# Two-layer transformer: pooling mixer, attention with bias, gated FFNs, final norm

A Trainium2 kernel in Tile, and a series of changes to it. Each change is traced through the code, then its result is given.

The kernel keeps activations transposed, features on the 128 partitions and tokens on the free dimension, and forms nearly every product from float32r high and low parts that `split_w`, `split` and `unit` make on ScalarE and on VectorE or GpSimd. Layer 0 works on three token chunks of 348, 348 and 344, with `psA` (2 slots of two banks), which holds the gate and up products of `phase_a`, and `psB` (4 slots of one bank). Python generators such as `phase_a`, `norm_gen` and `final_rstd` are advanced by `drain`, `weave` and explicit `next` calls, which fixes the order in which instructions are written. The framework derives every semaphore from the recorded reads and writes and gives a tile its slot at its first write. The last stretch of `layer1` runs under `tc.manual_schedule`, where PE, ScalarE, VectorE and GpSimd keep the written order.

## The inputs

The reference program's inputs, by name, type and shape:

~~~text
x: float32 [1, 1024, 1024]
meta_tokens: float32 [16, 1024]
rel_bias: float32 [32, 8]
mix_norm_g: float32 [2, 1024]
ffn_norm_g: float32 [2, 1024]
pool_w: float32 [1, 4, 256, 256]
pool_scale: float32 [1, 1024]
attn_w_qkv: float32 [1, 1024, 3072]
attn_w_o: float32 [1, 1024, 1024]
lambda_q1: float32 [1, 64]
lambda_k1: float32 [1, 64]
lambda_q2: float32 [1, 64]
lambda_k2: float32 [1, 64]
subln_g: float32 [1, 128]
ffn_w_gate: float32 [2, 1024, 2816]
ffn_w_up: float32 [2, 1024, 2816]
ffn_w_down: float32 [2, 2816, 1024]
final_norm_g: float32 [1024]
~~~

## The kernel

This version passes the check below. Parts that the changes do not touch are left out, as marked.

~~~python
import math
from contextlib import ExitStack, nullcontext
import numpy as np
import concourse.bass as bass
import concourse.tile as tile
from concourse import mybir
F32 = mybir.dt.float32
F32R = mybir.dt.float32r
AF = mybir.ActivationFunctionType
ALU = mybir.AluOpType
AX = mybir.AxisListType
P = 128
D = 1024
KT = D // P
N_META = 16
SEQ = 1024
L = SEQ + N_META
F = 2816
FT = F // P
NH = 8
HD = 64
WC = (348, 348, 344)
C0 = (0, 348, 696)
NCH = 3
WMAX = 348
XW = 384
HALO = 16
BANDW = P + HALO
ZPAD = 164
NWARM = 12
HOLD = 5
START = "s0 s2 m0 s4 t1 m1 h1 g00 q0 s6 l1 t0 q1 g01 m2 h0 m3 o p1 a0 q2 q3 a1 a2 l0 p0 t2 n g10 g11 x h2 r l2 p2"
FINLAG = (0, 14, 7)
LASTPOOL = 3
PAIRS = {1: 0, 3: 2, 5: 4, 7: 6}
OUTS = ({0: 0, 2: 1, 4: 3, 6: 5, 7: 7}, PAIRS, PAIRS)
JOB = 6
NPRE = 3
EARLY = 4
HALF = 512
OFF1 = {1: 0, 2: 512, 0: 768}
W1 = {1: 512, 2: 256, 0: 256}
NT = 6
NRING = 5
PLAN = [1, 0, 1, 2, 1, 0, 2, 13]
PLANB = [4, 3, 2, 6, 0, 3, 2, 1]
# ... lines 47 to 50 left out
KB = 116
NKB = 9
NBUCK = 32
MAXDIST = 128
EPS = 1e-6
NEG = -1e30
LAMBDA_INIT = 0.8 - 0.6 * math.exp(-0.3 * 1)
BW = 240
NU = BW + P - 1
VCOLS = {"mix0": 0, "ffn0": 8, "mix1": 16, "ffn1": 24, "fin": 32, "pscale": 40, "subg": 48}
PACE = {1: (1, 0.75, 1, 1, 0.7), 2: (4, 1, 1, 1.5, 0.7)}
ORD = {getattr(mybir.EngineType, n) for n in ("PE","Activation","DVE","Pool",)}
def kblocks(n):
    return [(b, min(KB, L - b * KB)) for b in range(-(-n // KB))]
def drain(*gens):
    gens = list(gens)
    while gens:
        for g in list(gens):
            if next(g, gens) is gens:
                gens.remove(g)
def fill(gen, n):
    for _ in range(n):
        next(gen, None)
def weave(main, side):
    debt = 0.0
    for lead in side:
        debt += lead or 0.0
        while debt >= 1.0:
            next(main, None)
            debt -= 1.0
def seq(*gens):
    for g in gens:
        yield from g
class Trunk:
    def __init__(self, ctx, tc, ap):
        self.ctx, self.tc, self.nc, self.ap = ctx, tc, tc.nc, ap
        nc = self.nc
        self.const = ctx.enter_context(tc.tile_pool(name="const", bufs=1))
        self.xnp = ctx.enter_context(tc.tile_pool(name="xnp", bufs=6))
        self.wk = ctx.enter_context(ExitStack())
        self.wp = self.wk.enter_context(tc.tile_pool(name="wp", bufs=4))
        self.keep = self.wk.enter_context(tc.tile_pool(name="keep", bufs=1))
        self.tw = WMAX
        self.nd = 0
        self.psA = ctx.enter_context(tc.tile_pool(name="psA", bufs=2, space=bass.MemoryType.PSUM))
        self.psB = ctx.enter_context(tc.tile_pool(name="psB", bufs=4, space=bass.MemoryType.PSUM))
        c = self.const
        self.ident = c.tile([P, P], F32, name="ident")
        self.ones = c.tile([P, P], F32, name="ones")
        self.vec = c.tile([P, 49], F32, name="vec")
        self.eps = c.tile([P, 1], F32, name="eps")
        self.flip = c.tile([P, P], F32, name="flip")
# ... lines 103 to 105 left out
        self.pre = {0: {"w": {}}}
    def gcol(self, nm, k):
        o = VCOLS[nm] + k
        return self.vec[:, o : o + 1]
    def psb(self, nm):
        return self.psB.tile([P, 512], F32, tag="b", name=nm)
    def psa(self, nm):
        return self.psA.tile([P, 2, 512], F32, tag="a", name=nm)
    def slot(self, i, dt, nm):
        return self.keep.tile([P, 3 * WMAX], dt, tag=f"d{i}", name=nm)
    def small(self, dt, nm):
        return self.keep.tile([P, WMAX], dt, tag="ah", bufs=7, name=nm)
    def fetch_w(self, src, pool, nm, tag, raw=None):
        if raw is None:
            raw = self.wp.tile([P, D], F32, tag="raw", bufs=2, name=f"raw_{nm}")
        self.nc.sync.dma_start(raw, src)
        return raw, pool, nm, tag
    def split_w(self, raw, pool, nm, tag, eng=None, pieces=1):
        nc = self.nc
        eng = eng or nc.vector
        if pool is self.keep:
            wh, wl = (self.slot(2 * self.nd + i, F32R, f"{nm}_{s}")[:, :D] for i, s in enumerate("hl"))
            self.nd = (self.nd + 1) % 4
        else:
            wh = pool.tile([P, D], F32R, tag=f"{tag}h", name=f"{nm}_h")
            wl = pool.tile([P, D], F32R, tag=f"{tag}l", name=f"{nm}_l")
        nc.scalar.copy(wh, raw)
        step = D // pieces
        for o in range(0, D, step):
            sl = slice(o, o + step)
            eng.tensor_tensor(wl[:, sl], raw[:, sl], wh[:, sl].bitcast(F32), op=ALU.subtract)
        return wh, wl
    def load_w(self, src, pool, nm, tag, eng=None, pieces=1):
        return self.split_w(*self.fetch_w(src, pool, nm, tag), eng, pieces)
    def mm3(self, out, w, x, first, last, skip=False):
# ... lines 141 to 146 left out
    def rstd_gen(self, out, h, a, b, nm, lag=9, wide=False, ys=None, extra=None):
        nc = self.nc
        w = b - a
        acc = self.tp.tile([P, self.tw], F32, tag="acc", bufs=3, name=f"acc_{nm}")
        terms = [acc]
        if ys:
            nc.scalar.activation(self.warm, next(ys)[:, 0:1].bitcast(F32), AF.Sqrt, bias=self.eps, scale=0.0)
        late = []
        for k in range(KT):
            if ys:
                next(ys)
                next(extra)
                if late:
                    late.pop()()
            sq = self.tp.tile([P, self.tw], F32, tag="sq", bufs=4, name=f"sq_{nm}_{k}")
            nc.scalar.activation(sq[:, :w], h[:, k, a:b], AF.Square)
            if ys and k == LASTPOOL + 1:
                acc = self.tp.tile([P, self.tw], F32, tag="acc", bufs=3, name=f"acc2_{nm}")
                terms.append(acc)
                n = 0
            elif ys and k == KT - 1:
                terms.append(sq)
            elif k:
                eng = nc.vector if (ys and k > LASTPOOL) or (w > WMAX and k % 2) else nc.gpsimd
                def add(eng=eng, acc=acc, x=(acc if n else prev), sq=sq):
                    eng.tensor_tensor(acc[:, :w], x[:, :w], sq[:, :w], op=ALU.add)
                if ys and eng is nc.vector:
                    late.append(add)
                else:
                    add()
                n = 1
            else:
                n = 0
            prev = sq
        for _ in range(lag):
            yield
        if ys:
            drain(extra)
        yield from self.rstd_tail(out, terms, w, nm, wide)
    def stat_mm(self, ps, t, w, i):
        blk = [(j, min(KB, w - j)) for j in range(0, w, KB)]
        for j, (o, n) in enumerate(blk):
            c = i * len(blk) + j
            self.nc.tensor.matmul(ps[:n, c : c + 1], t[:, o : o + n], self.ones[:, 0:1], start=True, stop=True)
    def rstd_tail(self, out, terms, w, nm, wide=False, ps=None):
        nc = self.nc
        acc = terms[0]
        if wide:
            pair = self.psa(f"msr_{nm}")
        given = ps is not None
        if not given:
            ps = pair[:, 0, :] if wide else self.psb(f"ms_{nm}")
        blk = [(j, min(KB, w - j)) for j in range(0, w, KB)]
        ncol, nt = len(blk), len(terms)
        rows = min(n for _, n in blk)
        st = self.tp.tile([P, 3, 5], F32, tag="st", bufs=2, name=f"st_{nm}")
        for i, t in enumerate(terms):
            if not given:
                self.stat_mm(ps, t, w, i)
        parts = [(0, ncol, KB)] if rows == KB else [(0, ncol - 1, KB), (ncol - 1, ncol, rows)]
        for c0, c1, n in parts:
            src = ps[:n, c0:c1]
            if nt > 1:
                src = st[:n, 2, c0:c1]
                nc.vector.tensor_reduce(src, ps[:n, : nt * ncol].rearrange("p (i j) -> p j i", j=ncol)[:, c0:c1, :], op=ALU.add, axis=AX.X)
            nc.scalar.activation(st[:n, 0, c0:c1], src, AF.Sqrt, bias=self.eps[:n], scale=1.0 / D)
            nc.vector.reciprocal(st[:n, 1, c0:c1], st[:n, 0, c0:c1])
        yield
        pr = pair[:, 1, :] if wide else self.psb(f"mr_{nm}")
        for j, (o, n) in enumerate(blk):
            nc.tensor.matmul(pr[:, o : o + n], st[:n, 1, j : j + 1].to_broadcast([n, P]), self.ident[:n, :n], start=True, stop=True)
        nc.scalar.copy(acc[:, :w], pr[:, :w])
        out[nm] = acc
    def rstd(self, h, a, b, nm, lag=0):
        out = {}
        drain(self.rstd_gen(out, h, a, b, nm, lag))
        return out[nm]
    def norm_gen(self, out, h, c, a, b, g, nm, lag=9, npool=3, acc=None, wide=False, ps=None):
        nc = self.nc
        w = b - a
        o = {}
        yield from self.rstd_gen(o, h, a, b, nm, lag, wide) if acc is None else self.rstd_tail(o, acc, w, nm, wide, ps)
        r = o[nm]
        yield
        xh = self.xnp.tile([P, KT, XW], F32R, tag="xx", name=f"xh_{nm}")
        xl = self.xnp.tile([P, KT, XW], F32R, tag="xx", name=f"xl_{nm}")
        for k in range(KT):
            t = self.tp.tile([P, WMAX], F32, tag="xt", bufs=3, name=f"xt_{nm}_{k}")
            nc.vector.scalar_tensor_tensor(t[:, :w], h[:, k, a:b], self.gcol(g, k), r[:, :w], op0=ALU.mult, op1=ALU.mult)
            nc.scalar.copy(xh[:, k, a:b], t[:, :w])
            eng = nc.gpsimd if (k % 2 == 1 and k // 2 < npool) else nc.vector
            eng.tensor_tensor(xl[:, k, a:b], t[:, :w], xh[:, k, a:b].bitcast(F32), op=ALU.subtract)
            yield
        out[c] = (xh, xl)
# ... lines 241 to 244 left out
    def new_h(self, nm, cs=range(NCH)):
        pools = (self.keep, self.keep, self.hp2)
        return [pools[c].tile([P, KT, WMAX], F32, tag=f"h{c}", name=f"h{c}_{nm}") for c in cs]
    def open_ffn_pools(self, ctx):
        tc = self.tc
        self.fp = ctx.enter_context(tc.tile_pool(name="fp", bufs=7, reuse_waits="tile"))
        self.tp = ctx.enter_context(tc.tile_pool(name="tp", bufs=2, reuse_waits="tile"))
        self.hp2 = ctx.enter_context(tc.tile_pool(name="hp2", bufs=1, reuse_waits="tile"))
    def band_setup(self, mx, raw):
        nc = self.nc
        zero = self.tp.tile([P, WMAX], F32, tag="xt", bufs=3, name="zero")[:, :ZPAD]
        self.bt = mx.tile([P, ZPAD + 4 * (BANDW + ZPAD)], F32R, name="bt")
        self.bdl = mx.tile([P, 4, HALO], F32R, name="bdl")
# ... lines 258 to 266 left out
        for g in range(4):
            d = raw[g // 2][:, 2 * BANDW + (g % 2) * HALO : 2 * BANDW + (g % 2) * HALO + HALO]
            nm = f"bt0_{g}"
            t = self.fp.tile([P, WMAX], F32R, tag="al", name=nm) if g % 2 else self.small(F32R, nm)
# ... lines 271 to 274 left out
    def tok_tile(self, c):
        n = WC[c] + (HALO if c else 0)
        return self.xnp.tile([P, 3, D], F32, tag="xx", name=f"tr_{c}"), [min(P, n - P * j) for j in range(3)]
    def tok_load(self, c, tok, order=(0, 1, 2)):
# ... lines 279 to 281 left out
        for j in order:
            r = rows[j]
            t0 = C0[c] - lead + P * j
            nc.sync.dma_start(xl[:r, j, :], ap["xtok"][t0 : t0 + r])
        return xl, rows
    def tok_tools(self, c, raw, rows):
        nc = self.nc
        xh = self.xnp.tile([P, 3, D], F32R, tag="xx", name=f"th_{c}")
        xl = self.xnp.tile([P, 3, D], F32R, tag="xx", name=f"tl_{c}")
        st = [self.tp.tile([P, 3], F32, tag="tst", bufs=6, name=f"tst_{c}_{j}") for j in range(3)]
        def stat(j):
            r = rows[j]
            nc.scalar.activation(xl[:r, j, :], raw[:r, j, :], AF.Square, accum_out=st[j][:r, 0:1])
            nc.scalar.activation(st[j][:r, 1:2], st[j][:r, 0:1], AF.Sqrt, bias=self.eps[:r], scale=1.0 / D)
            nc.vector.reciprocal(st[j][:r, 2:3], st[j][:r, 1:2])
        def hi(j, eng):
            r = rows[j]
            rs = st[j][:r, 2:3]
            src = raw[:r, j, :]
            if eng is nc.scalar:
                nc.scalar.activation(xh[:r, j, :], src, AF.Copy, scale=rs)
            else:
                eng.tensor_scalar(xh[:r, j, :], src, rs, None, op0=ALU.mult)
        def lo(j):
            r = rows[j]
            nc.vector.scalar_tensor_tensor(xl[:r, j, :], raw[:r, j, :], st[j][:r, 2:3], xh[:r, j, :].bitcast(F32), op0=ALU.mult, op1=ALU.subtract)
        return xh, xl, stat, hi, lo
# ... lines 309 to 324 left out
    def pool_split(self, c, ps, ks, pp):
        nc = self.nc
        w = WC[c]
        for k in ks:
            ph = self.small(F32R, f"ph_{c}_{k}")
            nc.scalar.activation(ph[:, :w], ps[k][:, :w], AF.Copy, scale=self.gcol("mix0", k))
            pl = self.fp.tile([P, WMAX], F32R, tag="al", name=f"pl_{c}_{k}")
# ... lines 332 to 344 left out
    def start(self, mx, tok, raw_band, pw, pre, nxt, load_rest):
# ... lines 346 to 361 left out
        stat(2)
        lo(0)
        hi(2, nc.scalar)
        lo(2)
        pw = [self.split_w(*x, nc.gpsimd) for x in pw]
        done = {"gu": {}, "d": {}}
        def gate_up(f, i):
            done["gu"].setdefault(f, []).append(self.split_w(*pre["gu"][f][0][i], nc.gpsimd))
        ps = [self.psb(f"pl_0_{k}") for k in range(4)]
        for i in range(2):
            p2 = self.psa(f"pl_0_{4 + 2 * i}")
            ps += [p2[:, 0, :], p2[:, 1, :]]
        for j in (1, 0, 2):
            jobs = [list(self.pool_mm(0, ps[k], k, t, j, j == 1, j == 2)) for k in range(KT)]
# ... lines 376 to 381 left out
        acc = self.tp.tile([P, WMAX], F32, tag="acc", bufs=3, name="acc_f00")
        terms = [acc]
        pp, sqs = {}, {}
        def split(*ks):
            self.pool_split(0, ps, ks, pp)
# ... lines 387 to 389 left out
        def square(g):
            for m in (2 * g, 2 * g + 1):
                sq = sqs[m] = self.tp.tile([P, WMAX], F32, tag="sq", bufs=4, name=f"sq_f00_{m}")
# ... lines 393 to 404 left out
        def sums(i):
            self.stat_mm(ms[0], terms[i], w, i)
# ... lines 407 to 414 left out
        V, S, G = nc.vector, nc.scalar, nc.gpsimd
# ... lines 416 to 435 left out
    def mix_gen(self, c, tok, pw, terms, lead, rate, given):
# ... lines 437 to 452 left out
        def square(g):
            for m in (2 * g, 2 * g + 1):
                sq = self.tp.tile([P, WMAX], F32, tag="sq", bufs=4, name=f"sq_f0{c}_{m}")
# ... lines 456 to 473 left out
    def ffn(self, l, xn, rng, done, head=None, hook=None, tailhook=None, nf=2, pre=None, begin=None, cs=range(NCH)):
# ... lines 475 to 477 left out
        def phase_a(f, c, g, u, by_k=False):
            a, b = rng[c]
            w = b - a
            xh, xl = xn[c]
            ps = self.psa(f"gu_{l}_{f}_{c}")
            for i in range(2 * KT):
                s, k = (i % 2, i // 2) if by_k else divmod(i, KT)
                ww = [t[:, k * P : k * P + P] for t in (g, u)[s]]
                self.mm3(ps[:, s, :w], ww, (xh[:, k, a:b], xl[:, k, a:b]), k == 0, k == KT - 1)
                if i % 2:
                    yield
            st = self.tp.tile([P, WMAX], F32, tag="silu", bufs=3, name=f"s_{l}_{f}_{c}")
            nc.scalar.activation(st[:, :w], ps[:, 0, :w], AF.Silu)
            at = st
            nc.vector.tensor_tensor(at[:, :w], ps[:, 1, :w], st[:, :w], op=ALU.mult)
            ah = self.small(F32R, f"ah_{l}_{f}_{c}")
            al = self.fp.tile([P, WMAX], F32R, tag="al", name=f"al_{l}_{f}_{c}")
            nc.scalar.copy(ah[:, :w], at[:, :w])
            nc.vector.tensor_tensor(al[:, :w], at[:, :w], ah[:, :w].bitcast(F32), op=ALU.subtract)
            acts[f, c] = (ah[:, :w], al[:, :w])
        def phase_b(j, fs, c, ms=range(KT)):
            a, b = rng[c]
            w = b - a
            h = self.hs[c]
            for m in ms:
                ps = self.psb(f"y_{l}_{j}_{c}_{m}")
                for i, f in enumerate(fs):
                    ww = [t[:, m * P : m * P + P] for t in down[f]]
                    self.mm3(ps[:, :w], ww, acts[f, c], i == 0, i == len(fs) - 1)
                nc.vector.tensor_tensor(h[:, m, a:b], h[:, m, a:b], ps[:, :w], op=ALU.add)
                yield
        def load_gu(f, eng=None):
            return (
                self.load_w(ap["gate"][l * FT + f], self.wp, f"g{l}_{f}", "w", eng),
                self.load_w(ap["up"][l * FT + f], self.wp, f"u{l}_{f}", "w", eng),
            )
        def load_d(f, eng=None):
            down[f] = self.load_w(ap["down"][l * FT + f], self.keep, f"d{l}_{f}", "d", eng)
        for j, fs in enumerate(chunks):
# ... lines 517 to 545 left out
            elif last:
                drain(self.down0(j - 1, acts), tw)
                for f in fs:
                    load_d(f)
                aa = [seq(*[phase_a(f, c, *ws[f]) for f in fs]) for c in cs]
                drain(seq(aa[0], aa[1], phase_b(j, fs, cs[0])))
                drain(phase_b(j, fs, cs[1], range(HOLD)), done(cs[0]))
                drain(aa[2])
                drain(phase_b(j, fs, cs[1], range(HOLD, KT)))
                tailhook()
                drain(phase_b(j, fs, cs[2]), done(cs[1]))
                drain(done(cs[2]))
            else:
# ... lines 559 to 562 left out
    def ring0(self, nm):
        self.nring = getattr(self, "nring", -1) + 1
        tag = ("wl", "raw", "wl")[self.nring % 3]
        if tag == "raw":
            return self.wp.tile([P, D], F32R, tag="raw", bufs=2, name=nm)
        return self.wp.tile([P, D], F32R, tag=tag, name=nm)
# ... lines 569 to 573 left out
    def raw0(self, src, nm):
        t = self.wp.tile([P, D], F32, tag="wh", name=nm)
        self.nc.sync.dma_start(t, src)
        return t
    def t0(self, nm):
# ... lines 579 to 581 left out
        return self.tp.tile([P, WMAX], F32, tag=tag, bufs=4 if tag == "sq" else 3, name=nm)
    def twist0(self, xn):
        V = self.nc.vector
        rows = [self.slot(i, F32R, f"tw_{i}") for i in range(8)]
        def row(i):
            return rows[i // 3][:, i % 3 * WMAX : i % 3 * WMAX + WMAX]
        T = self.T0 = {(n, hl, k): row((n - 1) * 8 + hl * 4 + k) for n in (1, 2, 3) for hl in range(2) for k in range(4)}
        for k in range(4):
            for hl in range(2):
                T[4, hl, k] = xn[1][hl][:, k, :WMAX]
        def part(j, i, k):
            return [xn[j][hl][:, 4 * i + k, :WMAX].bitcast(F32) for hl in range(2)]
        def pair(n, k):
            return [T[n, hl, k] for hl in range(2)]
        def diff(nm, a, b, op=ALU.subtract):
            d, e = self.t0(f"{nm}d"), self.t0(f"{nm}e")
            V.tensor_tensor(d, a[0], b[0], op=op)
            V.tensor_tensor(e, a[1], b[1], op=op)
            V.tensor_tensor(d, d, e, op=ALU.add)
            return d
# ... lines 602 to 627 left out
    def wino0(self, p, nm, src, xn, use):
        nc, ap = self.nc, self.ap
        V, G = nc.vector, nc.gpsimd
# ... lines 631 to 639 left out
        A = {(i + 1, k + 1): raw[i][:, k * HALF : k * HALF + HALF] for i in range(2) for k in range(2)}
        w2 = WC[2]
        xw = self.psa(f"xw_{nm}0_{p}")
        X, W = (xw[:, i, :WMAX] for i in range(2))
        def bank(t):
            return self.psb(f"{t}_{nm}0_{p}")
# ... lines 646 to 651 left out
        def bx(i, j):
            return lambda hl, k: xn[j][hl][:, 4 * i + k, : WC[j]]
        def bt(n):
            return lambda hl, k: self.T0[n, hl, k]
# ... lines 656 to 663 left out
        Y = bank("y0")[:, :WMAX]
# ... lines 665 to 681 left out
        Z = bank("z0")[:, :WMAX]
# ... lines 683 to 689 left out
    def gate0(self, p, xn, s):
        def use(i, j, t):
            if j == 2:
                d = self.t0(f"s2_{p}_{i}")[:, : WC[2]]
            else:
                d = t
            s[i, j] = d
            self.nc.scalar.activation(d, t, AF.Silu)
        yield from self.wino0(p, "g", "gate", xn, use)
    def up0(self, p, xn, s, acts):
        nc = self.nc
        def use(i, j, t):
# ... lines 702 to 704 left out
            al = self.fp.tile([P, WMAX], F32R, tag="al", name=f"al0_{p}_{i}_{j}")[:, : WC[j]]
# ... lines 706 to 724 left out
    def setup_bias(self):
# ... lines 726 to 728 left out
        self.lam = c.tile([P, 1], F32, name="lam")
        self.subg = c.tile([P, 1], F32, name="subg")
        with tc.tile_pool(name="su", bufs=1) as su:
            rb = su.tile([NBUCK + 1, NH], F32, name="rb")
            oh = su.tile([NBUCK + 1, NU + 1], F32, name="oh")
# ... lines 734 to 738 left out
            vs = su.tile([NH, NU + 1], F32, name="vs")
            nc.vector.tensor_copy(vs, ps[:NH, : NU + 1])
            nc.sync.dma_start(self.vdram, vs)
            lv = su.tile([P, 4, HD], F32, name="lv")
            for i in range(4):
                nc.sync.dma_start(lv[:, i, :], ap["lam"][i : i + 1, :].to_broadcast([P, HD]))
            pr = su.tile([P, 2, HD], F32, name="pr")
            nc.vector.tensor_tensor(pr[:, 0, :], lv[:, 0, :], lv[:, 1, :], op=ALU.mult)
            nc.vector.tensor_tensor(pr[:, 1, :], lv[:, 2, :], lv[:, 3, :], op=ALU.mult)
            sm = su.tile([P, 2], F32, name="sm")
            nc.vector.tensor_reduce(sm, pr, op=ALU.add, axis=AX.X)
            ex = su.tile([P, 2], F32, name="ex")
# ... lines 751 to 762 left out
    def attn_prep(self, h):
        s = self.pre.pop(h, {"w": {}})
        pl = self.ap_pool
        def new(i, n):
            nm = f"qk{i}_{h}"
            t = pl.tile([P, L], F32R, tag=f"qk{i}", name=nm) if h % 2 else self.slot(i, F32R, nm)
# ... lines 769 to 774 left out
        v = self.keep.tile([P, KT, WMAX], F32R, tag=f"h{c}", name=f"vhl_{h}").rearrange("p k n -> p (k n)")
        s["vhl"] = v[:KB, : NKB * 2 * P].rearrange("p (b n) -> p b n", n=2 * P)
        return s
    def proj_w(self, h, s, wi):
        if wi not in s["w"]:
            s["w"][wi] = self.load_w(self.ap["wqkv"][wi * NH + h], self.wp, f"w{wi}_{h}", "w", self.nc.gpsimd if h or wi == 2 else None, 4)
    def proj_step(self, h, s, xn, step):
        nc, ap = self.nc, self.ap
        wi, c = divmod(step, NCH)
        wt = s["w"][wi]
        if c == 1 and wi < 2:
            self.proj_w(h, s, wi + 1)
        a = N_META if (wi == 0 and c == 0) else 0
        b = WC[c]
        xh, xl = xn[c]
        ps = self.psb(f"pj_{h}_{wi}_{c}")
        for k in range(KT):
            ww = [t[:, k * P : k * P + P] for t in wt]
            self.mm3(ps[:, : b - a], ww, (xh[:, k, a:b], xl[:, k, a:b]), k == 0, k == KT - 1)
            if k % 2:
                yield
        o, w = C0[c] + a, b - a
        half = [slice(HD * m, HD * m + HD) for m in range(2)]
        if wi == 0:
            o -= N_META
            sc = HD ** -0.5
            for m in range(2):
                own, oth = half[m], half[1 - m]
                q = s["qs", m]
                nc.scalar.activation(q[own, o : o + w], ps[own, :w], AF.Copy, scale=sc)
                nc.vector.scalar_tensor_tensor(q[oth, o : o + w], ps[own, :w], sc, q[own, o : o + w].bitcast(F32), op0=ALU.mult, op1=ALU.subtract)
        elif wi == 1:
            for m in range(2):
                own, oth = half[m], half[1 - m]
                k = s["kd", m]
                nc.scalar.copy(k[own, o : o + w], ps[own, :w])
                nc.vector.tensor_tensor(s["kl"][own, o : o + w], ps[own, :w], k[own, o : o + w].bitcast(F32), op=ALU.subtract)
            if c == NCH - 1:
                for m in range(2):
                    own, oth = half[m], half[1 - m]
                    k = s["kd", m].bitcast(F32)
                    nc.sync.dma_start(k[oth, :], k[own, :])
        else:
            vt = self.small(F32, f"vt_{h}_{c}")
            nc.scalar.copy(vt[:, :w], ps[:, :w])
            s["vt", c] = vt
# ... lines 821 to 843 left out
    def scores(self, h, s, i):
# ... lines 845 to 860 left out
        for m in range(2):
            r = slice(HD * m, HD * m + HD)
            nc.gpsimd.tensor_copy(qz[m][r], s["qs", m][r, qsl])
        def score(out, m, ka, kb, low):
            if low:
                nc.tensor.matmul(out, qz[m], s["kl"][:, ka:kb], start=False, stop=True)
# ... lines 867 to 878 left out
        st6 = self.sp.tile([P, 6], F32, tag="st6", name=f"st6_{h}_{i}")
        negm, ssum, rs = (st6[:, 2 * z : 2 * z + 2] for z in range(3))
        E = [None, None]
# ... lines 882 to 885 left out
        for m in (1, 0):
# ... lines 887 to 891 left out
            if k0:
                nm2 = self.sp.tile([P, 2], F32, tag="nm2", bufs=2, name=f"nm2_{h}_{m}")
# ... lines 894 to 900 left out
            if k0:
                s2 = self.sp.tile([P, 1], F32, tag="s2", bufs=2, name=f"s2_{h}_{m}")
# ... lines 903 to 915 left out
    def flip_a(self, h, i, a):
# ... lines 917 to 919 left out
        ah = self.ap_pool.tile([KB, NKB, P], F32R, tag="ath", bufs=1, name=f"ath_{h}_{i}")
        al = self.ap_pool.tile([KB, NKB, P], F32R, tag="atl", bufs=1, name=f"atl_{h}_{i}")
# ... lines 922 to 932 left out
    def attend(self, h, s, i, aa, o8, ssq):
# ... lines 934 to 946 left out
        part = self.sp.tile([P, 2 * P], F32, tag="part", bufs=1, name=f"part_{h}_{i}")
# ... lines 948 to 950 left out
    def finish_head(self, h, o8, ssq):
        nc = self.nc
        st = self.sp.tile([P, 8], F32, tag="ost", bufs=2, name=f"ost_{h}")
        nc.scalar.activation(st, ssq, AF.Sqrt, bias=self.eps, scale=1.0 / (2 * HD))
        r8 = self.sp.tile([P, 8], F32, tag="r8", bufs=2, name=f"r8_{h}")
# ... lines 956 to 958 left out
    def store_head(self, h, o8, ox, rng):
        nc = self.nc
        for j in range(2):
# ... lines 962 to 965 left out
            if ox is None:
                pair = [self.ap_pool.tile([P, 512], F32R, tag="oo", bufs=2, name=f"oo{i}_{h}_{j}") for i in range(2)]
# ... lines 968 to 977 left out
    def new8(self, nm):
        a = [self.xnp.tile([P, 3, D], F32R, tag="xx", name=f"{nm}_{hl}").rearrange("p a b -> p (a b)") for hl in range(2)]
        return a, []
    def rest8(self, t, nm):
        t[1].append(self.xnp.tile([P, 3, D], F32R, tag="xx", name=f"{nm}_2").rearrange("p a b -> p (a b)"))
    def part8(self, t, hl, k):
        o = k * HALF if k < 6 else (2 * hl + k - 6) * HALF
        return (t[0][hl] if k < 6 else t[1][0])[:, o : o + HALF]
    def load_ox(self, j, t, h0, h1):
        lo = HALF * j
        for hl in range(2):
# ... lines 989 to 1015 left out
    def attention(self, xn, rng):
        tc = self.tc
        self.odram = tc.dram_tile((NH, 2, P, SEQ), F32, name="odram")
        with tc.tile_pool(name="att", bufs=1, reuse_waits="tile") as apool, tc.tile_pool(name="att_s", bufs=4, reuse_waits="tile") as sp:
            self.ap_pool, self.sp = apool, sp
            self.qz = [[apool.tile([P, P], F32R, tag=f"qz{j}{m}", name=f"qz{j}{m}") for m in range(2)] for j in range(2)]
# ... lines 1022 to 1035 left out
            for h in range(NH):
# ... lines 1037 to 1054 left out
                o8 = apool.tile([P, 8, P], F32, tag="o8", bufs=2, name=f"o8_{h}")
                ssq = sp.tile([P, 8], F32, tag="ssq", bufs=2, name=f"ssq_{h}")
# ... lines 1057 to 1100 left out
        return ox, ws, part
    def wo_part(self, ms, ox, ws, part):
        for n, m in enumerate(ms):
            if n % 2 == 0:
                pair = self.psa(f"wop_{m}")
            ps = part[m] = pair[:, n % 2, :]
            for k in range(NH - 1):
                ww = [t[:, k * P : k * P + P] for t in ws[m]]
                self.mm3(ps, ww, [self.part8(ox, hl, k) for hl in range(2)], k == 0, False)
    def wo_gen(self, ms, ox, ws, part):
        nc = self.nc
        h = self.hh[1]
# ... lines 1113 to 1134 left out
    def tt(self, nm, dt=F32):
        return self.tmp.tile([P, HALF], dt, tag="t", name=nm)
    def norm_half(self, j, g, nm, out):
# ... lines 1138 to 1150 left out
        st = self.tmp.tile([P, 2, 4], F32, tag="st", bufs=2, name=f"st_{nm}")
# ... lines 1152 to 1166 left out
        for k in range(KT):
# ... lines 1168 to 1173 left out
            yield
    def split(self, src, hi, lo, eng=None):
        self.nc.scalar.copy(hi, src)
        (eng or self.nc.vector).tensor_tensor(lo, src, hi.bitcast(F32), op=ALU.subtract)
    def unit(self, src, nm, pool=None, tag="u", eng=None, f2=False):
        t = (pool or self.ring).tile([P, 2, HALF], F32R, tag=tag, name=nm)
# ... lines 1180 to 1185 left out
    def raw2(self, srcs, nm):
        t = self.rawp.tile([P, 2, D], F32, tag="raw", name=nm)
# ... lines 1188 to 1190 left out
    def twist_gen(self, x):
        nc = self.nc
        V, G = nc.vector, nc.gpsimd
        def part(j, i, hl, k):
            return self.part8(x[j], hl, 4 * i + k).bitcast(F32)
        def diff(nm, a, b, op=ALU.subtract, eng=V):
            d, e = self.tt(f"{nm}d"), self.tt(f"{nm}e")
            V.tensor_tensor(d, a[0], b[0], op=op)
            eng.tensor_tensor(e, a[1], b[1], op=op)
            V.tensor_tensor(d, d, e, op=ALU.add)
            return d
        def more(nm, a, b):
            d = self.tt(f"{nm}d")
            V.tensor_tensor(d, a[0], b, op=ALU.add)
            V.tensor_tensor(d, d, a[1], op=ALU.add)
            return d
        tq = {(n, hl): self.tq.tile([P, 4, HALF], F32R, tag=f"T{n}{hl}", name=f"T{n}{hl}") for n, hl in ((3, 1), (2, 0), (2, 1), (1, 0), (1, 1))}
        self.T = {}
        for k in range(4):
            self.T.update({(n, hl, k): t[:, k, :] for (n, hl), t in tq.items()})
            for hl in range(2):
                self.T[4, hl, k] = self.part8(x[1], hl, k)
            o = (4 + k % 2) * HALF
            self.T[3, 0, k] = x[k // 2][1][0][:, o : o + HALF]
        def pair(n, k):
            return [self.T[n, hl, k] for hl in range(2)]
        for k in range(4):
            b11, b12, b21, b22 = ([part(j, i, hl, k) for hl in range(2)] for i in range(2) for j in range(2))
            t3 = diff(f"t3_{k}", b22, b12)
            self.split(t3, *pair(3, k))
            yield
            t2 = more(f"t2_{k}", b11, t3)
            self.split(t2, *pair(2, k))
            yield
            t1 = diff(f"t1_{k}", b12, b11)
            self.split(t1, *pair(1, k))
            yield
        yield True
        for k in range(4):
            t4 = diff(f"t4_{k}", [part(0, 1, hl, k) for hl in range(2)], [t.bitcast(F32) for t in pair(2, k)])
            self.split(t4, *pair(4, k))
            yield
        yield True
        for k in range(4):
            b12 = diff(f"b12_{k}", [part(0, 0, hl, k) for hl in range(2)], [t.bitcast(F32) for t in pair(1, k)], ALU.add, G)
            self.split(b12, *pair(4, k), G)
    def acts1(self, ps, f, lo, w, s, ah, al):
        nc = self.nc
        st = self.tt(f"s1_{f}_{lo}")
        nc.scalar.activation(st[:, :w], ps[:, 0, :w], AF.Silu)
        nc.vector.tensor_tensor(st[:, :w], ps[:, 1, :w], st[:, :w], op=ALU.mult)
        self.split(st[:, :w], ah[:, s, lo : lo + w], al[:, s, lo : lo + w])
    def plain_up(self, f, x, lo, w, gu, s, a):
        j, o = divmod(lo, HALF)
        ps = self.psa(f"gu1_{f}_{lo}")
        for i in range(2 * KT):
            g, k = i % 2, i // 2
            ww = [t[:, (k % 4) * P : (k % 4) * P + P] for t in gu[g][k // 4]]
            self.mm3(ps[:, g, :w], ww, [self.part8(x[j], hl, k)[:, o : o + w] for hl in range(2)], k == 0, k == KT - 1)
            if i % 2:
                yield
        self.acts1(ps, f, lo, w, s, *a)
    def gu_units(self, f, nm, late=None):
        ap = self.ap
        raw = self.raw2([ap["gate"][FT + f], ap["up"][FT + f]], f"raw_{nm}")
        return [[self.unit(raw[:, g, i * HALF : i * HALF + HALF], f"{nm}_{g}{i}", *((late, f"e{g}{i}") if late and g + i else ())) for i in range(2)] for g in range(2)]
    def wino(self, p, nm, src, x, use):
        nc, ap = self.nc, self.ap
        V, G = nc.vector, nc.gpsimd
        held = {}
        def hold(i, j, b):
            if nm == "u" and i == j == 1:
                t = self.actp.tile([P, HALF], F32, tag="ex", name=f"c{nm}_{p}_{i}{j}")
# ... lines 1264 to 1272 left out
        A = {(i + 1, k + 1): raw[:, i, k * HALF : k * HALF + HALF] for i in range(2) for k in range(2)}
        S = dict(enumerate(self.z, 1))
        def sub(o, a, b, op=ALU.subtract):
            G.tensor_tensor(S[o], a, b, op=op)
        xw = self.psa(f"xw_{nm}_{p}")
        X, W = xw[:, 0, :], xw[:, 1, :]
# ... lines 1279 to 1283 left out
        def bx(i, j):
            return lambda hl, k: self.part8(x[j], hl, 4 * i + k)
        def bt(n):
            return lambda hl, k: self.T[n, hl, k]
# ... lines 1288 to 1291 left out
        Y = self.psb(f"y2_{nm}_{p}")
# ... lines 1293 to 1307 left out
        Z = self.psb(f"y3_{nm}_{p}")
# ... lines 1309 to 1315 left out
    def new_a(self, p):
        return [self.actp.tile([P, 2, 2 * HALF], F32R, tag=f"a{i}", name=f"a{i}_{p}") for i in "hl"]
# ... lines 1318 to 1322 left out
    def up_gen(self, p, x, s, a):
# ... lines 1324 to 1326 left out
        yield from self.wino(p, "u", "up", x, use)
    def down_raw(self, p):
        return self.raw2([self.ap["down"][FT + 2 * p + i] for i in range(2)], f"raw_d_{p}")
    def down_unit(self, p, raw, q, pool=None, tag="u"):
        return self.unit(raw[:, :, 2 * q * P : 2 * q * P + 2 * P], f"d_{p}_{q}", pool, tag, f2=True)
    def down_mm(self, ps, u, e, a, lo, w, fs, first, last):
        for i in fs:
            ww = [t[:, i * 2 * P + e * P : i * 2 * P + e * P + P] for t in u]
            self.mm3(ps, ww, [t[:, i, lo : lo + w] for t in a], first and i == fs[0], last and i == fs[-1])
    def down_add(self, m, lo, w, ps):
        h = self.H[:, m, lo : lo + w]
        self.nc.vector.tensor_tensor(h, h, ps, op=ALU.add)
    def down_gen(self, p, a):
        raw = self.down_raw(p)
        for q in range(4):
            u = self.down_unit(p, raw, q)
            for e in range(2):
                m = 2 * q + e
                for lo in (0, HALF):
                    ps = self.psb(f"yd_{p}_{m}_{lo}")
                    self.down_mm(ps, u, e, a, lo, HALF, (0, 1), True, True)
                    self.down_add(m, lo, HALF, ps)
                yield
# ... lines 1350 to 1355 left out
    def down_last(self, p, us, a, lo, w):
        ps = [self.psa(f"yd_{p}_0_{lo}")[:, 0, :w]] + [self.psb(f"yd_{p}_{m}_{lo}")[:, :w] for m in range(1, 5)]
        for m in range(5):
            self.down_mm(ps[m], us[m // 2], m % 2, a, lo, w, (0,), True, False)
        yield a[0][:, 1, lo:]
        for m in range(KT):
            if m > 4:
                ps.append(self.psb(f"yd_{p}_{m}_{lo}")[:, :w])
                self.down_mm(ps[m], us[m // 2], m % 2, a, lo, w, (0,), True, False)
            self.down_mm(ps[m], us[m // 2], m % 2, a, lo, w, (1,), False, True)
            self.down_add(m, lo, w, ps[m])
            yield
    def final_rstd(self, c, ro, ys=None, extra=None):
        nc = self.nc
        w, o = W1[c], OFF1[c]
        h = self.H[:, :, o : o + w]
        for _ in self.rstd_gen(ro, h, 0, w, f"fin{c}", FINLAG[c], c == 1, ys, extra):
            if ys:
                for k in (1, 4, 6):
                    nc.scalar.activation(h[:, k, :], h[:, k, :], AF.Copy, scale=self.gcol("fin", k))
            yield
    def final_out(self, c, ro, pk=()):
        nc, ap = self.nc, self.ap
        w, o = W1[c], OFF1[c]
        h = self.H[:, :, o : o + w]
        r = ro[f"fin{c}"]
        for k in range(KT):
            hk = h[:, k, :]
            if k in pk:
                nc.gpsimd.tensor_tensor(hk, hk, r[:, :w], op=ALU.mult)
            else:
                nc.vector.scalar_tensor_tensor(hk, hk, self.gcol("fin", k), r[:, :w], op0=ALU.mult, op1=ALU.mult)
            if k in OUTS[c]:
                k0 = OUTS[c][k]
                nc.sync.dma_start(ap["out"].rearrange("(k p) n -> p k n", p=P)[:, k0 : k + 1, o : o + w], h[:, k0 : k + 1, :])
            yield
    def layer1(self, ox, ws, part):
        nc, tc, ap = self.nc, self.tc, self.ap
        NP = FT // 2
        with ExitStack() as right, ExitStack() as left:
            with tc.using_default_side("right"):
                hp = right.enter_context(tc.tile_pool(name="hp", bufs=1, reuse_waits="tile"))
                self.tmp = right.enter_context(tc.tile_pool(name="tmp", bufs=NT, reuse_waits="tile"))
            self.H = H = hp.tile([P, KT, 2 * HALF], F32, name="H")
# ... lines 1400 to 1404 left out
            for i in range(2):
                t = self.keep.tile([P, KT, WMAX], F32R, tag=f"h{i}", name=f"wor_{i}").rearrange("p k n -> p (k n)")
                raw = self.wp.tile([P, D], F32, tag="raw", bufs=2, name=f"raw_wor_{i}")
# ... lines 1408 to 1416 left out
            self.rawp = left.enter_context(tc.tile_pool(name="rawp", bufs=2, reuse_waits="tile"))
            self.ring = left.enter_context(tc.tile_pool(name="ring", bufs=NRING, reuse_waits="tile"))
            self.actp = left.enter_context(tc.tile_pool(name="actp", bufs=1, reuse_waits="tile"))
            self.z = [self.actp.tile([P, HALF], F32, tag=f"z{i}", name=f"z{i}") for i in range(4)]
# ... lines 1421 to 1423 left out
            def plain(j, f):
                if f not in gu:
                    gu[f] = self.gu_units(f, f"c{f}{j}")
                yield from self.plain_up(f, x, j * HALF, HALF, gu[f], f % 2, a)
            def paced(gen, side, step):
                for n, _ in enumerate(gen):
                    if n % step == step - 1 and side:
                        if next(side[0], True):
                            side.clear()
            drain(seq(plain(0, 0), plain(0, 1)), n1)
            del gu[0]
            tqx = ExitStack()
            self.tq = tqx.enter_context(tc.tile_pool(name="tq", bufs=1, reuse_waits="tile"))
            tw = self.twist_gen(x)
            paced(seq(plain(1, 1), plain(1, 0)), [tw], 4)
            paced(self.down_gen(0, a), [tw], 2)
            a = self.new_a(1)
            one = [tw]
            paced(seq(plain(1, 2), plain(1, 3)), one, 4)
            while one and not next(tw):
                pass
            del gu[2]
            paced(seq(plain(0, 3), plain(0, 2)), [tw], 3)
            for p in range(2, NP - 1):
                s = {}
# ... lines 1449 to 1452 left out
            p = NP - 1
            drain(tw)
            tqx.close()
            late = left.enter_context(tc.tile_pool(name="late", bufs=1, reuse_waits="tile"))
            self.tp = left.enter_context(tc.tile_pool(name="tpl", bufs=2, reuse_waits="tile"))
            self.tw = HALF
            prev, a = a, self.new_a(p)
            gu = [self.gu_units(2 * p, "e0"), None]
            aa = lambda s, c: self.plain_up(2 * p + s, x, OFF1[c], W1[c], gu[s], s, a)
            down = self.down_gen(p - 1, prev)
            drain(aa(0, 1))
            drain(down)
            drain(aa(0, 2))
            drain(aa(0, 0))
            gu[1] = self.gu_units(2 * p + 1, "e1", late)
            raw = self.down_raw(p)
            us = [self.down_unit(p, raw, q, late, f"d{q}") for q in range(4)]
            drain(aa(1, 1))
            drain(self.down_chunk(p, us, a, OFF1[1], W1[1]))
            ro = {}
            drain(seq(aa(1, 2), self.down_chunk(p, us, a, OFF1[2], W1[2])), self.final_rstd(1, ro))
            o1 = self.final_out(1, ro)
            tail = self.final_rstd(2, ro)
            for n, _ in enumerate(aa(1, 0)):
                next(tail, None)
                if n % 2:
                    next(o1)
            drain(tail)
            extra = seq(o1, self.final_out(2, ro))
            with tc.manual_schedule(engines=ORD):
                drain(self.final_rstd(0, ro, self.down_last(p, us, a, OFF1[0], W1[0]), extra))
                drain(self.final_out(0, ro, (1, 4, 6)))
    def run(self):
        nc, tc, ap = self.nc, self.tc, self.ap
        full = [(0, w) for w in WC]
        tail = [(N_META, WC[0]), (0, WC[1]), (0, WC[2])]
        self.hdram = hdram = tc.dram_tile((P, KT, L), F32, name="hdram")
        with ExitStack() as fctx:
# ... lines 1491 to 1496 left out
            warm = self.warm = self.const.tile([P, 1], F32, name="warm")
            nc.scalar.activation(warm, self.eps, AF.Sqrt)
            mctx = ExitStack()
            mx = mctx.enter_context(tc.tile_pool(name="mx", bufs=1, reuse_waits="tile"))
# ... lines 1501 to 1504 left out
            for j in range(2):
                t = self.tp.tile([P, WMAX], F32, tag="silu", bufs=3, name=f"raw_band{j}")
# ... lines 1507 to 1541 left out
            def head(c):
                w = WC[c]
                acc = self.tp.tile([P, WMAX], F32, tag="acc", bufs=3, name=f"acc_f0{c}")
# ... lines 1545 to 1558 left out
                for n, _ in enumerate(self.norm_gen(xn0, self.hs[c], c, 0, w, "ffn0", f"f0{c}", acc=terms)):
                    yield PACE[c][3] if n < 2 else PACE[c][4]
            def hook():
                mctx.close()
                self.setup_bias()
            def done(c):
                yield from self.norm_gen(xn1, self.hs[c], c, 0, WC[c], "mix1", f"m1{c}", wide=c > 0)
                nc.sync.dma_start(hdram[:, :, C0[c] : C0[c] + WC[c]], self.hs[c][:, :, : WC[c]])
            def tailhook():
                for wi in range(3):
                    self.proj_w(0, self.pre[0], wi)
            self.ffn(0, xn0, full, done, head, hook, tailhook, pre=pre, begin=begin)
        ox, ws, part = self.attention(xn1, tail)
        self.layer1(ox, ws, part)
def t5_bucket(n):
    max_exact = NBUCK // 2
# ... lines 1575 to 1607 left out
def kernel(**inputs):
# ... lines 1609 to 1612 left out
    def cols(w, nt):
        return con(w.reshape(KT, P, nt, P).transpose(2, 1, 0, 3).reshape(nt, P, D))
# ... lines 1615 to 1617 left out
    def gv(a):
        return a.reshape(KT, P).T
# ... lines 1620 to 1641 left out
    for name, a in arrs.items():
        arrays[f"in_{name}_dram"] = a
        ap[name] = nc.dram_tensor(f"in_{name}_dram", a.shape, mybir.dt.from_np(a.dtype), kind="ExternalInput").ap()
    ap["out"] = nc.dram_tensor("out_0_dram", (D, SEQ), F32, kind="ExternalOutput").ap()
# ... lines 1646 to 1650 left out
~~~

## The check

Each version is built for the chip and then run in the instruction-level simulator with its race detector on. The run must end, and the outputs must be finite and agree with the reference within bounds. A version can fail by a data race (a PSUM bank conflict among them), a semaphore race, a deadlock, NaN or inf, wrong values, a read of memory that it has not written, or a refusal by the build. The simulator fills memory that was never written with NaN and refuses most reads of bytes that still belong to an earlier tile. Tile gives a tile its slot at its first write; tiles of one tag take their slots in the order in which the code first writes them, while other ready work may be reordered; a deadlock over slots is found when the kernel is built.

## Change 1, to the kernel above

~~~diff
--- before.py
+++ after.py
@@ -90,7 +90,7 @@
         self.wk = ctx.enter_context(ExitStack())
         self.wp = self.wk.enter_context(tc.tile_pool(name="wp", bufs=4))
         self.keep = self.wk.enter_context(tc.tile_pool(name="keep", bufs=1))
-        self.tw = WMAX
+        self.tw, self.nacc, self.nsq = WMAX, 3, 4
         self.nd = 0
         self.psA = ctx.enter_context(tc.tile_pool(name="psA", bufs=2, space=bass.MemoryType.PSUM))
         self.psB = ctx.enter_context(tc.tile_pool(name="psB", bufs=4, space=bass.MemoryType.PSUM))
@@ -147,7 +147,7 @@
     def rstd_gen(self, out, h, a, b, nm, lag=9, wide=False, ys=None, extra=None):
         nc = self.nc
         w = b - a
-        acc = self.tp.tile([P, self.tw], F32, tag="acc", bufs=3, name=f"acc_{nm}")
+        acc = self.tp.tile([P, self.tw], F32, tag="acc", bufs=self.nacc, name=f"acc_{nm}")
         terms = [acc]
         if ys:
             nc.scalar.activation(self.warm, next(ys)[:, 0:1].bitcast(F32), AF.Sqrt, bias=self.eps, scale=0.0)
@@ -158,10 +158,10 @@
                 next(extra)
                 if late:
                     late.pop()()
-            sq = self.tp.tile([P, self.tw], F32, tag="sq", bufs=4, name=f"sq_{nm}_{k}")
+            sq = self.tp.tile([P, self.tw], F32, tag="sq", bufs=self.nsq, name=f"sq_{nm}_{k}")
             nc.scalar.activation(sq[:, :w], h[:, k, a:b], AF.Square)
             if ys and k == LASTPOOL + 1:
-                acc = self.tp.tile([P, self.tw], F32, tag="acc", bufs=3, name=f"acc2_{nm}")
+                acc = self.tp.tile([P, self.tw], F32, tag="acc", bufs=self.nacc, name=f"acc2_{nm}")
                 terms.append(acc)
                 n = 0
             elif ys and k == KT - 1:
@@ -184,7 +184,8 @@
             drain(extra)
         yield from self.rstd_tail(out, terms, w, nm, wide)
     def stat_mm(self, ps, t, w, i):
-        blk = [(j, min(KB, w - j)) for j in range(0, w, KB)]
+        kb = KB if w % P else P
+        blk = [(j, min(kb, w - j)) for j in range(0, w, kb)]
         for j, (o, n) in enumerate(blk):
             c = i * len(blk) + j
             self.nc.tensor.matmul(ps[:n, c : c + 1], t[:, o : o + n], self.ones[:, 0:1], start=True, stop=True)
@@ -196,14 +197,15 @@
         given = ps is not None
         if not given:
             ps = pair[:, 0, :] if wide else self.psb(f"ms_{nm}")
-        blk = [(j, min(KB, w - j)) for j in range(0, w, KB)]
+        kb = KB if w % P else P
+        blk = [(j, min(kb, w - j)) for j in range(0, w, kb)]
         ncol, nt = len(blk), len(terms)
         rows = min(n for _, n in blk)
         st = self.tp.tile([P, 3, 5], F32, tag="st", bufs=2, name=f"st_{nm}")
         for i, t in enumerate(terms):
             if not given:
                 self.stat_mm(ps, t, w, i)
-        parts = [(0, ncol, KB)] if rows == KB else [(0, ncol - 1, KB), (ncol - 1, ncol, rows)]
+        parts = [(0, ncol, kb)] if rows == kb else [(0, ncol - 1, kb), (ncol - 1, ncol, rows)]
         for c0, c1, n in parts:
             src = ps[:n, c0:c1]
             if nt > 1:
@@ -777,7 +779,7 @@
         return s
     def proj_w(self, h, s, wi):
         if wi not in s["w"]:
-            s["w"][wi] = self.load_w(self.ap["wqkv"][wi * NH + h], self.wp, f"w{wi}_{h}", "w", self.nc.gpsimd if h or wi == 2 else None, 4)
+            s["w"][wi] = self.load_w(self.ap["wqkv"][wi * NH + h], self.wp, f"w{wi}_{h}", "w", self.nc.gpsimd if h else None, 4)
     def proj_step(self, h, s, xn, step):
         nc, ap = self.nc, self.ap
         wi, c = divmod(step, NCH)
@@ -1369,7 +1371,7 @@
         nc = self.nc
         w, o = W1[c], OFF1[c]
         h = self.H[:, :, o : o + w]
-        for _ in self.rstd_gen(ro, h, 0, w, f"fin{c}", FINLAG[c], c == 1, ys, extra):
+        for _ in self.rstd_gen(ro, h, 0, w, f"fin{c}", FINLAG[c], c > 0, ys, extra):
             if ys:
                 for k in (1, 4, 6):
                     nc.scalar.activation(h[:, k, :], h[:, k, :], AF.Copy, scale=self.gcol("fin", k))
@@ -1379,12 +1381,13 @@
         w, o = W1[c], OFF1[c]
         h = self.H[:, :, o : o + w]
         r = ro[f"fin{c}"]
+        rv = ro.get((f"fin{c}", "p"), r)
         for k in range(KT):
             hk = h[:, k, :]
             if k in pk:
                 nc.gpsimd.tensor_tensor(hk, hk, r[:, :w], op=ALU.mult)
             else:
-                nc.vector.scalar_tensor_tensor(hk, hk, self.gcol("fin", k), r[:, :w], op0=ALU.mult, op1=ALU.mult)
+                nc.vector.scalar_tensor_tensor(hk, hk, self.gcol("fin", k), rv[:, :w], op0=ALU.mult, op1=ALU.mult)
             if k in OUTS[c]:
                 k0 = OUTS[c][k]
                 nc.sync.dma_start(ap["out"].rearrange("(k p) n -> p k n", p=P)[:, k0 : k + 1, o : o + w], h[:, k0 : k + 1, :])
@@ -1455,7 +1458,7 @@
             tqx.close()
             late = left.enter_context(tc.tile_pool(name="late", bufs=1, reuse_waits="tile"))
             self.tp = left.enter_context(tc.tile_pool(name="tpl", bufs=2, reuse_waits="tile"))
-            self.tw = HALF
+            self.tw, self.nacc, self.nsq = HALF, 4, 3
             prev, a = a, self.new_a(p)
             gu = [self.gu_units(2 * p, "e0"), None]
             aa = lambda s, c: self.plain_up(2 * p + s, x, OFF1[c], W1[c], gu[s], s, a)
@@ -1474,11 +1477,22 @@
             o1 = self.final_out(1, ro)
             tail = self.final_rstd(2, ro)
             for n, _ in enumerate(aa(1, 0)):
-                next(tail, None)
+                if n < 6:
+                    next(tail)
                 if n % 2:
                     next(o1)
-            drain(tail)
-            extra = seq(o1, self.final_out(2, ro))
+            o2 = self.final_out(2, ro)
+            def plan():
+                next(tail)
+                next(tail)
+                yield
+                next(o1)
+                yield
+                next(tail, None)
+                yield
+                yield from o1
+                yield from o2
+            extra = plan()
             with tc.manual_schedule(engines=ORD):
                 drain(self.final_rstd(0, ro, self.down_last(p, us, a, OFF1[0], W1[0]), extra))
                 drain(self.final_out(0, ro, (1, 4, 6)))
~~~

The change gives the tail's acc and sq tags their own buffer counts, uses 128-row statistic blocks where the width allows, makes fin2 wide, moves one weight split to VectorE and steps tail, o1 and o2 through plan(). Two things are to be checked: whether plan() sets ro["fin2"] before final_out(2, ro) reads it, and whether the psA, acc and sq slots are released in the order the manual schedule needs.

`FINLAG[2]` is 7 and `rstd_tail` yields once, so `tail` suspends 8 times and reaches `out[nm] = acc` on its ninth step. The loop over `aa(1, 0)` has 8 passes: `if n < 6:` takes 6 steps of `tail`, and `o1` takes 4. `plan()` takes steps 7 and 8, one step of `o1`, then `next(tail, None)`, the ninth. The body of `o2` starts only at `yield from o2`, so `ro["fin2"]` is set before `r = ro[f"fin{c}"]` reads it. `plan()` yields 14 times; `rstd_gen` takes 8 and drains 6.

In `psA`, 2 slots, the last `gu1` tile is read by `acts1` before the manual schedule and `down_last`'s tile by `down_add` before the first `next(extra)`, so `msr_fin2` finds a slot. Tag acc has 4 slots for exactly 4 tiles: `acc_fin1`, `acc_fin2`, `acc_fin0`, `acc2_fin0`. With 3 sq slots, `sq_fin0_6` needs the GpSimd add of k = 3 and `sq_fin0_7` the add that `late.pop()()` issues at k = 6; both are written earlier. The two tags still total 7 tiles of 2 KiB.

Verdict: it passes the check.

Result: the version passed the check.

## Change 2, to the kernel above

~~~diff
--- before.py
+++ after.py
@@ -549,12 +549,12 @@
                     load_d(f)
                 aa = [seq(*[phase_a(f, c, *ws[f]) for f in fs]) for c in cs]
                 drain(seq(aa[0], aa[1], phase_b(j, fs, cs[0])))
-                drain(phase_b(j, fs, cs[1], range(HOLD)), done(cs[0]))
-                drain(aa[2])
-                drain(phase_b(j, fs, cs[1], range(HOLD, KT)))
-                tailhook()
+                drain(seq(phase_b(j, fs, cs[1], range(HOLD)), aa[2], phase_b(j, fs, cs[1], range(HOLD, KT))), done(cs[0]))
+                tailhook(1)
                 drain(phase_b(j, fs, cs[2]), done(cs[1]))
+                tailhook(0)
                 drain(done(cs[2]))
+                tailhook(2)
             else:
                 sg = {}
                 drain(self.gate0(j, xn, sg))
@@ -777,7 +777,7 @@
         return s
     def proj_w(self, h, s, wi):
         if wi not in s["w"]:
-            s["w"][wi] = self.load_w(self.ap["wqkv"][wi * NH + h], self.wp, f"w{wi}_{h}", "w", self.nc.gpsimd if h or wi == 2 else None, 4)
+            s["w"][wi] = self.load_w(self.ap["wqkv"][wi * NH + h], self.wp, f"w{wi}_{h}", "w", self.nc.gpsimd if h else None, 4)
     def proj_step(self, h, s, xn, step):
         nc, ap = self.nc, self.ap
         wi, c = divmod(step, NCH)
@@ -1385,10 +1385,10 @@
                 nc.gpsimd.tensor_tensor(hk, hk, r[:, :w], op=ALU.mult)
             else:
                 nc.vector.scalar_tensor_tensor(hk, hk, self.gcol("fin", k), r[:, :w], op0=ALU.mult, op1=ALU.mult)
+            yield
             if k in OUTS[c]:
                 k0 = OUTS[c][k]
                 nc.sync.dma_start(ap["out"].rearrange("(k p) n -> p k n", p=P)[:, k0 : k + 1, o : o + w], h[:, k0 : k + 1, :])
-            yield
     def layer1(self, ox, ws, part):
         nc, tc, ap = self.nc, self.tc, self.ap
         NP = FT // 2
@@ -1564,9 +1564,8 @@
             def done(c):
                 yield from self.norm_gen(xn1, self.hs[c], c, 0, WC[c], "mix1", f"m1{c}", wide=c > 0)
                 nc.sync.dma_start(hdram[:, :, C0[c] : C0[c] + WC[c]], self.hs[c][:, :, : WC[c]])
-            def tailhook():
-                for wi in range(3):
-                    self.proj_w(0, self.pre[0], wi)
+            def tailhook(wi):
+                self.proj_w(0, self.pre[0], wi)
             self.ffn(0, xn0, full, done, head, hook, tailhook, pre=pre, begin=begin)
         ox, ws, part = self.attention(xn1, tail)
         self.layer1(ox, ws, part)
~~~

The change runs done(cs[0]) beside aa[2], splits tailhook into three calls in order 1, 0, 2, moves one weight split to VectorE and puts final_out's yield before its DMA. Two things are to be checked: whether every xnp, psB and wp slot taken in the new order is released by work that can run first, and whether every output DMA of final_out is still issued after its rows are final.

`xnp` has 6 slots, held by `xh` and `xl` of three chunks. `aa[0]` is drained before `done(cs[0])` starts, so its two tiles get chunk 0's slots; `done(cs[1])` and `done(cs[2])` start after `aa[2]`. In `psB`, 4 slots, each `y_` tile is freed by its own add. The lag of 9 puts `ms_m10` and `mr_m10` at steps 10 and 11, after the 5 `HOLD` steps and inside `aa[2]`, whose PSUM tiles are all in `psA`; their readers on ScalarE need no later `psB` tile. `tailhook(1)` stands after `aa[2]`, the last reader of `ws[f]`, and three projection weights fit the 4 slots of wh and of wl.

`final_out` now yields between scaling row block k and the DMA of `k0 : k + 1`, so the DMA is written at the next resume, with every row already scaled. Meanwhile `down_last` writes columns 768 to 1023 of `H`, while `o1` and `final_out(2, ro)` own 0 to 767. `seq`, `drain(extra)` and the last `drain` exhaust each generator, so the DMA of k = 7, written after the eighth yield, is also issued.

Verdict: it passes the check.

Result: the version passed the check.

## Change 3, on top of change 1

~~~diff
--- before.py
+++ after.py
@@ -217,6 +217,8 @@
         pr = pair[:, 1, :] if wide else self.psb(f"mr_{nm}")
         for j, (o, n) in enumerate(blk):
             nc.tensor.matmul(pr[:, o : o + n], st[:n, 1, j : j + 1].to_broadcast([n, P]), self.ident[:n, :n], start=True, stop=True)
+        if nm == "fin0":
+            out[nm, "p"] = pr
         nc.scalar.copy(acc[:, :w], pr[:, :w])
         out[nm] = acc
     def rstd(self, h, a, b, nm, lag=0):
@@ -779,7 +781,7 @@
         return s
     def proj_w(self, h, s, wi):
         if wi not in s["w"]:
-            s["w"][wi] = self.load_w(self.ap["wqkv"][wi * NH + h], self.wp, f"w{wi}_{h}", "w", self.nc.gpsimd if h else None, 4)
+            s["w"][wi] = self.load_w(self.ap["wqkv"][wi * NH + h], self.wp, f"w{wi}_{h}", "w", self.nc.gpsimd if h or wi == 2 else None, 4)
     def proj_step(self, h, s, xn, step):
         nc, ap = self.nc, self.ap
         wi, c = divmod(step, NCH)
~~~

The change lets final_out(0) take its VectorE scale directly from the PSUM tile mr_fin0 and returns head 0's third weight split to GpSimd. Two things are to be checked: whether mr_fin0 keeps its psB slot and contents until final_out's last VectorE read, and whether the GpSimd split of w2_0 finishes writing its low part before proj_step's matmuls read it.

`fin0` is not wide, so `pr` is `self.psb("mr_fin0")`, and two broadcast matmuls of 128 columns fill its 256 columns. Its slot is one of 4; `yd` tiles 5, 6 and 7 and `ms_fin0` precede it, and `down_add` and `tensor_reduce` read those earlier in VectorE's order. No printed line writes a `psB` tile after it, and its release waits for every reader. `final_out(0)` reads it for k = 0, 2, 3, 5, 7 with `hk` in SBUF, so one tensor input lies in PSUM; k = 1, 4, 6 go to GpSimd and read `r`, the SBUF copy. The Trainium skill's page "PSUM — Partial Sum Buffer" says that even reads by two engines of one bank and quadrant at the same time collide; bank-level dependencies order the ScalarE copy before VectorE's reads.

`proj_w` with pieces 4 writes w2_0's low part as four GpSimd subtractions of 256 columns, in SBUF only. `proj_step` passes those columns to `mm3`, written later, so the matmuls wait on GpSimd's semaphore. The Trainium skill's page "GPSIMD Engine Reference" states that completion means that the data has landed in SBUF.

Verdict: it passes the check.

Result: the version passed the check.
